# A change to a kernel

A Trainium2 kernel in Tile. Each change is traced through the code before it is run; then its result is given, and at the end why.

## The inputs

From the reference program:

~~~python
D_MODEL = 1024
BATCH = 1
SEQ = 1024
DEPTH = 1
CTX_LEN = 256
GRID_W = 64
RET_HEADS = 4
RET_DK = 128
RET_DV = 128
RET_QK = RET_HEADS * RET_DK
RET_V = RET_HEADS * RET_DV
DIFF_HEADS = 4
DIFF_HD = 64
DIFF_DV = 2 * DIFF_HD
DIFF_QK = DIFF_HEADS * 2 * DIFF_HD
DIFF_V = DIFF_HEADS * DIFF_DV
MIX_WIDTH = RET_V + DIFF_V
IN_COLS = 2 * RET_QK + 2 * RET_V + 2 * DIFF_QK + DIFF_V
D_FF = 2816
CONV_WIDTH = 3
CHUNK = 128
Q_BLOCK = 128
ROPE_BASE = 10000.0
EPS = 1e-6
GN_EPS = 1e-5
N_MOD = 6
kernel_name = "hybrid_retention_diffattn_dit_layer"
_drawn_inputs = setup_inputs
def setup_inputs(seed: int = 0) -> dict:
    key = jax.random.key(seed)
    ks = jax.random.split(key, 20)
    f32 = jnp.float32
    D = D_MODEL
    a = 5.0 + jnp.arange(RET_HEADS, dtype=f32)
    base_logit = jnp.log(2.0 ** a - 1.0)
    return {
        "x": jax.random.normal(ks[0], (BATCH, SEQ, D), f32),
        "c": jax.random.normal(ks[1], (BATCH, D), f32),
        "ctx": jax.random.normal(ks[2], (BATCH, CTX_LEN, D), f32),
        "c_ctx": jax.random.normal(ks[3], (D,), f32),
        "w_mod": jax.random.normal(ks[4], (DEPTH, D, N_MOD * D), f32) * (0.5 * D ** -0.5),
        "b_mod": jax.random.normal(ks[5], (DEPTH, N_MOD * D), f32) * 0.02,
        "norm1_g": 1.0 + 0.02 * jax.random.normal(ks[6], (DEPTH, D), f32),
        "w_in": jax.random.normal(ks[7], (DEPTH, D, IN_COLS), f32) * D ** -0.5,
        "ret_decay_logit": base_logit[None, None, :] + 0.1 * jax.random.normal(ks[8], (DEPTH, 2, RET_HEADS), f32),
        "ret_gn_g": 1.0 + 0.02 * jax.random.normal(ks[9], (DEPTH, 2, RET_V), f32),
        "diff_lambda": 0.1 * jax.random.normal(ks[10], (DEPTH, 4, DIFF_HD), f32),
        "diff_subln_g": 1.0 + 0.02 * jax.random.normal(ks[11], (DEPTH, DIFF_V), f32),
        "w_out": jax.random.normal(ks[12], (DEPTH, MIX_WIDTH, D), f32) * MIX_WIDTH ** -0.5,
        "norm2_g": 1.0 + 0.02 * jax.random.normal(ks[13], (DEPTH, D), f32),
        "w_up": jax.random.normal(ks[14], (DEPTH, D, 2 * D_FF), f32) * D ** -0.5,
        "conv_w": jax.random.normal(ks[15], (DEPTH, CONV_WIDTH, 2 * D_FF), f32) * CONV_WIDTH ** -0.5,
        "conv_b": 0.02 * jax.random.normal(ks[16], (DEPTH, 2 * D_FF), f32),
        "w_down": jax.random.normal(ks[17], (DEPTH, D_FF, D), f32) * D_FF ** -0.5,
        "final_g": 1.0 + 0.02 * jax.random.normal(ks[18], (D,), f32),
    }
def setup_inputs(seed=0):
    import zlib
    import numpy as np
    out = dict(_drawn_inputs(seed))
    spreads = {}
    factors = {'norm1_g': 6.214,
     'ret_gn_g': 8.0,
     'diff_lambda': 5.072,
     'diff_subln_g': 8.0,
     'norm2_g': 8.0,
     'conv_b': 8.0,
     'final_g': 2.903}
    for name, (base, spread) in spreads.items():
        noise = np.random.default_rng([zlib.crc32(name.encode()), seed]).standard_normal(out[name].shape)
        drawn = base * np.exp(spread * noise) if base else spread * noise
        out[name] = __import__('jax').numpy.asarray(drawn.astype(out[name].dtype))
    for name, factor in factors.items():
        out[name] = (out[name] * factor).astype(out[name].dtype)
    return out
~~~

## The kernel

This version passes the check below. Parts that the changes do not touch are left out, as marked.

~~~python
import itertools
from contextlib import ExitStack, nullcontext
import concourse.bass as bass
import concourse.tile as tile
from concourse import mybir
from concourse._compat import with_exitstack
F32 = mybir.dt.float32
F32R = mybir.dt.float32r
BF16 = mybir.dt.bfloat16
AF = mybir.ActivationFunctionType
ALU = mybir.AluOpType
AX = mybir.AxisListType
PSUM = bass.MemoryType.PSUM
DRAM = bass.MemoryType.DRAM
P = 128
D = 1024
KD = D // P
L = 1024
NT = L // P
LC = 256
NTC = LC // P
LK = LC + L
NKT = LK // P
H = 4
# ... lines 25 to 44 left out
K_K = K_M + 2 * P
NCONST = K_K + 2 * H
R_BMOD = 0
R_GN = 6144
R_FG = R_GN + 1024
R_DEC = R_FG + 1024
R_LAM = R_DEC + 8
TAIL = 2
GAP = 128
SPARE = (16, 4)
MOD_TICKS = 7
FIRST_LOADS = (22, 23, 25, 26, 28, 30)
OPS = dict(S="scores", M="least", E="exp", R="ratio", C="combine", T="turn", K="turned", V="values", O="out", Q="square", f="rstd", n="norm", Y="final", h="high", l="low")
TAU = dict(S0=0.6383, M0=1.1607, E0=1.3358, S1=0.0000, M1=0.2496, E1=0.5394, R=1.5264, C=1.9075, T0=2.7282, K0=2.9894, T1=2.0034, K1=2.3845, T2=2.5020, K2=2.8031, V0=3.2166, V1=3.3979, V2=3.4379, O=3.5960, Q=3.7453, f=4.1465, n=4.3243, Y=4.9985, h=5.1177, l=5.1770)
FORCE = (mybir.EngineType.PE, mybir.EngineType.DVE, mybir.EngineType.Activation, mybir.EngineType.SP)
def r32(ap):
    return ap.bitcast(F32)
@with_exitstack
def kernel_body(
# ... lines 64 to 74 left out
    w_out: bass.AP,
# ... lines 76 to 78 left out
):
# ... lines 80 to 82 left out
    edge = ctx.enter_context(tc.tile_pool(name="edge", bufs=1, side="right"))
    dr = ctx.enter_context(tc.tile_pool(name="dr", bufs=1, space=DRAM))
# ... lines 85 to 96 left out
    def rsqrt(out_ap, in_ap, mul, eps, n):
        nc.vector.tensor_scalar(out=out_ap, in0=in_ap, scalar1=mul, scalar2=eps, op0=ALU.mult, op1=ALU.add)
        return nc.gpsimd.tensor_tensor(out=out_ap, in0=out_ap, in1=mhalf[:, :n], op=ALU.pow).ins
    def in_order(start, engines=FORCE, end=None):
        last = {}
        for ins in nc.cur_bb.bb.instructions[start:end]:
            if ins.engine not in engines:
                continue
            if ins.engine in last:
                tc.add_manual_dep(ins, last[ins.engine].name, mybir.DependencyInfo(mybir.DependencyClass.NoSync, mybir.DependencyReason.DATA), reason="order")
            last[ins.engine] = ins
# ... lines 108 to 113 left out
    rqk_d = [dr.tile([P, NT, 4, P], F32, name=f"rqk{h}") for h in range(H)]
    kvg_d = [dr.tile([P, H, 4, 2, P], F32, name=f"kvg{g}") for g in range(NKT // 2)]
    ROW_KB, ROW_V, ROW_G, ROW_KF = 0, 1, 2, (3, 2)
    g1_d = dr.tile([P, D], F32, name="g1d")
    g2_d = dr.tile([P, D], F32, name="g2d")
    dq_d = [dr.tile([2, 64, 2, L], F32, name=f"dq{h}") for h in range(H)]
    dk_d = [dr.tile([2, 64, 2, LK], F32, name=f"dk{h}") for h in range(H)]
    dv_d = dr.tile([LK, 512], F32, name="dvd")
    x1_d = [dr.tile([P, D], F32, name=f"x1d{t}") for t in range(NT)]
    M = NF // 2
# ... lines 124 to 130 stand in the diff
    aload = ctx.enter_context(ExitStack())
    with ExitStack() as p1:
        pctx = p1.enter_context(ExitStack())
        late = p1.enter_context(ExitStack())
        wr = late.enter_context(tc.tile_pool(name="wr", bufs=2, side="right"))
        raws = ExitStack()
        xr = raws.enter_context(tc.tile_pool(name="xr", bufs=1, side="right"))
# ... lines 138 to 140 left out
        ps_a = psl.enter_context(tc.tile_pool(name="psa1", bufs=2, space=PSUM))
        pst = psx.enter_context(tc.tile_pool(name="pst1", bufs=3, space=PSUM))
        ps_b = psx.enter_context(tc.tile_pool(name="psb1", bufs=3, space=PSUM, side="right"))
        mm_tiles = [itertools.cycle([ps_a] * 2 + [ps_b] * 3)]
        def mm_tile(name):
            return next(mm_tiles[0]).tile([P, 512], F32, name=name, tag="mm")
# ... lines 147 to 158 left out
        def slice_load(src):
            n = next(n_slices)
            raw = raw_pools[n % len(raw_pools)]().tile([P, 2, 512], F32, name="raw")
            nc.sync.dma_start(out=raw, in_=src)
            pool = slice_pools[n % len(slice_pools)]()
            whi = pool.tile([P, 2, 512], F32R, name="whi")
            wlo = pool.tile([P, 2, 512], F32R, name="wlo")
            return raw, whi, wlo
        def split_slice(raw, whi, wlo):
            nc.scalar.copy(whi, raw)
            nc.vector.tensor_tensor(out=wlo, in0=raw, in1=r32(whi), op=ALU.subtract)
        def stream_parts(b):
            sl = []
            def load():
                kk = len(sl)
                sl.append(slice_load(w_in[b][:, 2 * kk : 2 * kk + 2, :]))
                return sl[-1]
# ... lines 176 to 178 left out
        def stream_block(b):
            get, load = stream_parts(b)
# ... lines 181 to 187 left out
        def load_rope(kind):
            rtab = rp.tile([P, 2, L], F32, name="rtab")
            nc.sync.dma_start(out=rtab, in_=rope[:, kind])
            return rtab
        def load_kvg(h, g, nm, r0, n, bufs=3):
# ... lines 193 to 211 left out
        class Step:
# ... lines 213 to 221 left out
            def first_state(self):
# ... lines 223 to 227 left out
                for c in range(NTC):
                    dst = rt.tile([P, P], F32, name="Sf")
# ... lines 230 to 249 left out
            def update(self, nxt):
                pu = pst.tile([P, P], F32, name="puf", tag="tr")
                mm(pu, self.kk, self.v, start=True, stop=True)
                nxt.S = rt.tile([P, P], F32, name="Sf")
                state_step(nxt.S, self.S, pu, self.h, 0)
# ... lines 255 to 281 left out
        def states_before():
# ... lines 283 to 285 left out
            def ask():
                if pairs:
                    waiting.append(load_kvg(*pairs.pop(0), "b", ROW_KB, 2, bufs=5))
# ... lines 289 to 291 left out
        def states_after(seq, waiting, ask):
            kv = ahead = prev = Sb = None
            for h, c in seq + [(None, None)]:
# ... lines 295 to 300 left out
                if cur is not None:
# ... lines 302 to 304 left out
                    if cc == 1:
                        prev = None
                        Sb = sb.tile([P, NT, P], F32, name="Sb") if hc < H - 1 else rt.tile([P, NT, P], F32, name="Sb", bufs=1)
                        Sbs.append(Sb)
                    dst = rt.tile([P, P], F32, name="S0", tag="Sf") if cc == 1 else Sb[:, NT - 1 if cc == 0 else cc - 3, :]
                    state_step(dst, prev, pu, hc, 1)
                    prev = dst
                if c is not None:
                    yield
        def context_keys(h):
            steps["ctx"] = load_kvg(h, 0, "c", ROW_V, 2, 1)
        def outputs():
            n_steps = H * NT
            for n in range(-2, n_steps + 4):
# ... lines 319 to 324 left out
                yield
                if 0 <= n < n_steps:
                    steps[n].output()
                yield
                if 0 <= n < n_steps and n % NT < NT - 1:
                    steps[n].update(steps[n + 1])
                if new and (n + 1) % NT == 0:
                    steps[n + 1].first_state()
                if 0 <= n + 2 < n_steps and (n + 2) % NT == 0:
                    context_keys((n + 2) // NT)
                if 0 <= n - 1 < n_steps:
                    steps[n - 1].gate()
                yield
        side = {"g": iter(()), "rate": 0.0, "due": 0.0}
        def tick():
            side["due"] += side["rate"]
            while side["due"] >= 1.0:
                side["due"] -= 1.0
                next(side["g"], None)
        def beside(g, rate, due=0.0):
            for _ in side["g"]:
                pass
            side.update(g=g, rate=rate, due=due)
        def natural(wget, lhs, tiles, finish):
            for t in tiles:
                pt = mm_tile("pn")
                for k in range(KD):
                    passes(pt, lhs(t, k), wget(k, 0, 512), k == 0, k == KD - 1)
                    tick()
                finish(t, pt)
        def store_to(dst, func=AF.Copy, scale=1.0, c0=0, center=False):
            def fin(t, pt):
                st = ev.tile([P, 4, P], F32, name="st", bufs=3)
                nc.scalar.activation(st.rearrange("p h e -> p (h e)"), pt, func, scale=scale)
                if center:
# ... lines 360 to 362 left out
                    nc.vector.tensor_tensor(out=st, in0=st, in1=mu.unsqueeze(2).to_broadcast([P, 4, P]), op=ALU.subtract)
                nc.sync.dma_start(out=dst(c0 + t), in_=st)
# ... lines 365 to 370 left out
        def decayed(xa, h, hf):
            o = er.tile([P, 4, 2, P], F32, name="xq", tag="xhl")
            for d in range(2):
                nc.gpsimd.tensor_tensor(out=o[:, :, d], in0=xa.rearrange("p (t l) -> p t l", l=P), in1=qd[:, h, d].unsqueeze(1).to_broadcast([P, 4, P]), op=ALU.mult)
            nc.sync.dma_start(out=rqk_d[h][:, 4 * hf : 4 * hf + 4, 2:4], in_=o)
        def split_store(src, dst):
            n = src.shape[-1]
            hl = er.tile([P, 2, 512], F32R, name="xhl")
            nc.scalar.copy(hl[:, 0, :n], src)
            nc.vector.tensor_tensor(out=hl[:, 1, :n], in0=src, in1=r32(hl[:, 0, :n]), op=ALU.subtract)
            newest["sp"] = nc.sync.dma_start(out=dst.rearrange("m p a l -> (m p) a l"), in_=r32(hl[:, :, :n])).ins
        def rotated(pt, dst, rtab, blk, scale, col0, h, hf):
            xa = er.tile([P, 512], F32, name="xa")
            xb = er.tile([P, 512], F32, name="xb")
            for q in range(P // blk):
                o = (q ^ 1) * blk
                nc.scalar.activation(xb[q * blk : (q + 1) * blk, :], pt[o : o + blk, :], AF.Copy, scale=scale)
            cs = rtab[:, 0, hf * 512 : (hf + 1) * 512]
            sn = rtab[:, 1, hf * 512 : (hf + 1) * 512]
            nc.vector.scalar_tensor_tensor(out=xa, in0=pt, scalar=scale, in1=cs, op0=ALU.mult, op1=ALU.mult)
# ... lines 391 to 407 left out
        def transposed(wget, dst, rtab, blk, scale, col0, order, nat=False, also=None):
            todo = []
            for h, hf in order:
# ... lines 411 to 416 left out
                xa = rotated(pt, dst, rtab, blk, scale, col0, h, hf)
# ... lines 418 to 455 left out
        def modulated2(i):
            acc = maccs.pop(i)
            if i in (0, 3):
                dst = g1_d if i == 0 else g2_d
# ... lines 460 to 478 left out
        with ExitStack() as p0:
            xp = p0.enter_context(tc.tile_pool(name="xp", bufs=1))
# ... lines 481 to 493 left out
            def row_sums(d):
                prs[d] = ps_b.tile([P, 512], F32, name="pr", tag="mm")
                raw = wts.pop(d)
# ... lines 497 to 536 left out
            wget, load = stream_parts(2)
# ... lines 538 to 546 left out
            def feature(d):
                raw = xraw[:, d, :]
# ... lines 549 to 566 left out
            def context_rows():
                raws.close()
                cp = pctx.enter_context(tc.tile_pool(name="cp", bufs=1, side="right", reuse_waits="tile"))
                cT.extend(cp.tile([P, KD, LC], F32R, name=f"cT{a}") for a in range(2))
# ... lines 571 to 581 left out
            raw, whi, wlo = load()
# ... lines 583 to 626 left out
            part = [pool.tile([P, 512], F32, name="pn", tag="mm") for pool in (ps_a, ps_a, ps_b, ps_b)]
            xc, halves2, n_pinned = [], second_half(), None
            squared = {1: (None, 4, 5), 2: (6, None, None), 3: (7, None, None)}
            for d in range(KD):
# ... lines 631 to 638 left out
                if d == 4:
                    n_pinned = len(nc.cur_bb.bb.instructions)
                    for t in range(NTC):
                        xc.append(xp.tile([P, D], F32, name=f"xc{t}"))
# ... lines 643 to 675 left out
        er = p1.enter_context(tc.tile_pool(name="er", bufs=2, reuse_waits="tile"))
        rp = p1.enter_context(tc.tile_pool(name="rp", bufs=1, reuse_waits="tile"))
        rc = late.enter_context(tc.tile_pool(name="rc", bufs=1, reuse_waits="tile"))
# ... lines 679 to 684 left out
        m2p = m2c.enter_context(tc.tile_pool(name="m2p", bufs=1, reuse_waits="tile"))
        raw_pools.append(lambda: m2p)
        slice_pools.append(lambda: m2p)
        rtab = load_rope(1)
# ... lines 689 to 701 left out
        with tc.tile_pool(name="rc0", bufs=1) as r0:
# ... lines 703 to 723 left out
            nc.scalar.activation(ez, ez, AF.Exp)
# ... lines 725 to 736 left out
            nc.scalar.activation(cd, lg, AF.Exp, scale=float(P))
            for h in range(H):
                for d in range(2):
                    l1 = lg[:, d * H + h : d * H + h + 1]
                    nc.scalar.activation(dec[:, h, d, :], dec[:, h, d, :], AF.Exp, scale=l1)
                    nc.vector.tensor_tensor(out=dec[:, h, d, :], in0=dec[:, h, d, :], in1=mk[:, d, :], op=ALU.mult)
                    nc.scalar.activation(qd[:, h, d, :], qd[:, h, d, :], AF.Exp, scale=l1)
                    nc.scalar.activation(kd[:, h, d : d + 1], kd[:, h, d : d + 1], AF.Exp, scale=l1)
        wg = stream_block(1)
        rtab = load_rope(0)
        natural(wg, ctx_lhs, range(NTC), context_decayed)
        transposed(wg, [q[:, :, 1] for q in rqk_d], rtab, 64, RET_SCALE, 0, by_head, True)
        wg = stream_block(0)
        transposed(wg, [q[:, :, 0] for q in rqk_d], rtab, 64, 1.0, 0, by_head, also=decayed)
        beside(iter(()), 0.0)
        raw_pools.pop()
        slice_pools.pop()
        pctx.close()
        m2c.close()
        rtx = p1.enter_context(ExitStack())
        sb = rtx.enter_context(tc.tile_pool(name="sb", bufs=H - 1, side="right", reuse_waits="tile"))
        rt = rtx.enter_context(tc.tile_pool(name="rt", bufs=2, side="right", reuse_waits="tile"))
        states = states_before()
        wg = stream_block(3)
        beside(states, 36 / 58, -2.5)
        natural(wg, lat_lhs, range(NT), store_to(kvg_row(ROW_G), func=AF.Silu, c0=NTC))
        wg = stream_block(6)
        beside(outputs(), 1.05, -12.0)
        natural(wg, lat_lhs, range(NT), store_to(dv_row, c0=NTC))
        rtab = load_rope(1)
        wg = stream_block(4)
        transposed(wg, dq_d, rtab, 32, -DIFF_SCALE, 0, by_head[: -TAIL - 2])
        mm_tiles[0] = itertools.cycle([ps_a])
        transposed(wg, dq_d, rtab, 32, -DIFF_SCALE, 0, by_head[-TAIL - 2 : -TAIL])
        beside(iter(()), 0.0)
        rtx.close()
        late.close()
        psx.close()
        def loads(name, bufs=1, **kw):
            return aload.enter_context(tc.tile_pool(name=name, bufs=bufs, side="right", reuse_waits="tile", **kw))
# ... lines 777 to 779 left out
        at0 = first_aT.enter_context(tc.tile_pool(name="at0", bufs=2, side="right", reuse_waits="tile"))
        pss = {m: loads(f"pss{m}", space=PSUM) for m in (1, 0)}
        n_units = NT * H
        units = {}
        class Unit:
            def __init__(self, i):
# ... lines 786 to 788 left out
                self.mt = al.tile([P, 2], F32, name="mt", bufs=3)
                self.s = al.tile([P, 2], F32, name="sa", bufs=5)
                self.pa, self.p, self.pt, self.aT = {}, {}, {}, None
            def scores(self, m):
                self.pa[m] = pss[m].tile([P, 1536], F32, name="pA")
                qs = slice(self.qt % 4 * P, (self.qt % 4 + 1) * P)
                for c0, c1 in ((0, 512), (512, 1024), (1024, LK)):
                    for i in range(2):
                        mm(self.pa[m][:, c0:c1], self.q[:, i, m, qs], self.k[:, m, c0:c1], start=(i == 0), stop=(i == 1))
            def least(self, m):
# ... lines 799 to 805 stand in the diff
                nc.vector.scalar_tensor_tensor(out=self.r, in0=self.r, scalar=self.s[:, 0:1], in1=nlam, op0=ALU.mult, op1=ALU.mult)
            def combine(self):
                nc.vector.scalar_tensor_tensor(out=self.p[0], in0=self.p[1], scalar=self.r, in1=self.p[0], op0=ALU.mult, op1=ALU.add)
            def turn(self, g):
                self.pt[g] = psa.tile([P, 4, P], F32, name="pt", tag="s", bufs=2)
                for i in range(min(4, NKT - 4 * g)):
                    nc.tensor.transpose(self.pt[g][:, i, :], self.p[0][:, (4 * g + i) * P : (4 * g + i + 1) * P], ident)
            def turned(self, g):
                if self.aT is None:
                    self.aT = (at if self.i > 1 else at0).tile([P, NKT, P], F32, name="aT")
                n = min(4, NKT - 4 * g)
                nc.scalar.copy(self.aT[:, 4 * g : 4 * g + n, :], self.pt[g][:, :n, :])
# ... lines 818 to 822 left out
            def out(self):
                self.o = at.tile([P, P], F32, name="oa")
                nc.scalar.copy(self.o, self.pv)
            def square(self):
                self.ss = at.tile([P, 1], F32, name="ssa")
                jk = at.tile([P, P], BF16, name="jka")
                nc.scalar.activation(jk, self.o, AF.Square, accum_out=self.ss)
                self.e = at.tile([P, 1], F32, name="e")
                nc.gpsimd.tensor_tensor(out=self.e, in0=self.s[:, 0:1], in1=self.s[:, 0:1], op=ALU.mult)
            def rstd(self):
                nc.vector.scalar_tensor_tensor(out=self.ss, in0=self.e, scalar=EPS * P, in1=self.ss, op0=ALU.mult, op1=ALU.add)
                self.pool_ins = nc.gpsimd.tensor_tensor(out=self.ss, in0=self.ss, in1=mhalf[:, :1], op=ALU.pow)
            def norm(self):
                nc.scalar.activation(self.o, self.o, AF.Copy, scale=self.ss)
            def final(self):
                self.y = yraw("y12" if self.qt < 4 else "y22", self.h)[:, self.qt % 4 * P : (self.qt % 4 + 1) * P]
                self.py = psa.tile([P, P], F32, name="pty", tag="s", bufs=2)
                nc.tensor.transpose(self.py, self.o, ident)
            def high(self):
                nc.scalar.activation(self.y, self.py, AF.Copy, scale=self.gain)
            def low(self):
                if self.qt == 3:
                    opb[self.h] = op_tile("b", self.h)
                    nc.scalar.copy(opb[self.h][:, 0, :], yraw("y12", self.h))
                    later.append(dict(out=opb[self.h][:, 1, :], in0=yraw("y12", self.h), in1=r32(opb[self.h][:, 0, :]), op=ALU.subtract))
                if self.qt == 7:
                    s2, y22, y12 = (yraw(n, self.h) for n in ("s2", "y22", "y12"))
# ... lines 850 to 855 left out
        def load(i):
            h, qt = divmod(i, NT)
            ms = ((1, 2), (0, 1)) if i == 0 else ((0, 2),)
            behind = iter(FIRST_LOADS if i == 0 else ())
            def spaced():
                n = next(behind, None)
                return nullcontext() if n is None else tc.issue_after(steps[n].pool_ins)
            if qt == 0:
                cur["k"] = ak[h % 2].tile([P, 2, LK], F32R, name="ks")
            if qt % 4 == 0:
                cur["q"] = (aq0, aq1)[qt // 4].tile([P, 2, 2, 4 * P], F32R, name="qhl")
            if qt % 4 == 0:
                for a in range(2):
                    with spaced():
                        nc.gpsimd.dma_start(out=cur["q"][a * 64 : (a + 1) * 64], in_=dq_d[h].rearrange("m p a l -> p a m l")[:, :, :, qt * P : (qt + 4) * P])
            if qt == 0:
                for m0, m1 in ms:
                    for a in range(2):
                        with spaced():
                            nc.gpsimd.dma_start(out=cur["k"][a * 64 : (a + 1) * 64, m0:m1], in_=dk_d[h].rearrange("m p a l -> p a m l")[:, a, m0:m1])
            if qt == 0:
                cur["v"] = av.tile([P, NKT, P], F32, name="va")
                nc.gpsimd.dma_start(out=cur["v"], in_=dv_d[:, h * P : (h + 1) * P].rearrange("(c p) e -> p c e", p=P))
            return dict(cur)
# ... lines 880 to 889 left out
        class LastQueries:
            def __init__(self, h, hf):
                self.h, self.hf = h, hf
                self.pt = ps_a.tile([P, 512], F32, name="pl", tag="mm")
                self.xa = er.tile([P, 512], F32, name="xa")
                self.xb = er.tile([P, 512], F32, name="xb")
# ... lines 896 to 909 left out
                self.hl = er.tile([P, 2, 512], F32R, name="xhl")
# ... lines 911 to 918 left out
            def rotated_on_gpsimd(self):
                for q in range(4):
                    nc.sync.dma_start(out=self.xb[q * 32 : (q + 1) * 32, :], in_=self.xa[(q ^ 1) * 32 : ((q ^ 1) + 1) * 32, :])
                self.hl = er.tile([P, 2, 512], F32R, name="xhl")
                done = []
                for o, a, b, op in (
                    (self.xa, self.xa, self.cs, ALU.mult),
                    (self.xb, self.xb, self.sn, ALU.mult),
                    (self.hl[:, 0, :], self.xa, self.xb, ALU.add),
                    (self.xa, self.xa, self.xb, ALU.add),
                    (self.hl[:, 1, :], self.xa, r32(self.hl[:, 0, :]), ALU.subtract),
                ):
                    done.append(nc.gpsimd.tensor_tensor(out=o, in0=a, in1=b, op=op).ins)
# ... lines 932 to 957 left out
        begin(2, "E1", "S0")
        in_order(start, FORCE[:3])
        last_sum = qb.rotated_on_gpsimd()
        qb.store()
        psl.close()
# ... lines 963 to 969 stand in the diff
        return [op_tile(tag, k, f"{name}{k}") for k in range(4)]
    PLACES = dict(s2=0, s3=2, y12=4, y22=6)
    raw_tiles = {}
    def yraw(n, k):
        key = n, k // 2
        if key not in raw_tiles:
# ... lines 976 to 1043 stand in the diff
        psa = p2.enter_context(tc.tile_pool(name="psa", bufs=1, space=PSUM, reuse_waits="tile"))
        start = len(nc.cur_bb.bb.instructions)
        order = sorted(TAU.items(), key=lambda it: it[1] % 1.0)
        for n in range(n_units + 8):
            if 2 < n < n_units:
                units[n] = Unit(n)
                vars(units[n]).update(fore[n])
            for op, t in order:
# ... lines 1052 to 1060 stand in the diff
                ak.append(loads("ak1"))
            if n + 3 < n_units:
                with tc.issue_after(units[n - 5].pool_ins.ins) if n >= 5 else nullcontext():
                    fore.append(load(n + 3))
        in_order(start)
        tc.add_manual_dep(last_sum, units[0].pool_ins.ins.name, mybir.DependencyInfo(mybir.DependencyClass.NoSync, mybir.DependencyReason.DATA), reason="order")
    while later:
        next_op()
    aload.close()
    wrS.close()
    ctx_r = ctx.enter_context(ExitStack())
    wst = ctx_r.enter_context(tc.tile_pool(name="wst", bufs=2, side="right"))
    wop = ctx_r.enter_context(tc.tile_pool(name="wop", bufs=6, side="right"))
    def split_op(src):
        hi = wop.tile([P, 4, P], F32R, name="whi")
        lo = wop.tile([P, 4, P], F32R, name="wlo")
        nc.scalar.copy(hi, src)
        nc.vector.tensor_tensor(out=lo, in0=src, in1=r32(hi), op=ALU.subtract)
        return hi, lo
    def raw_load(name, src, pool=None):
        o = (pool or wst).tile([P, KD, P], F32, name=name)
        nc.sync.dma_start(out=o, in_=src)
# ... lines 1083 to 1089 left out
    x1hp = rawp.enter_context(tc.tile_pool(name="x1h", bufs=1, side="right"))
    rwp = rawp.enter_context(tc.tile_pool(name="rwp", bufs=1, side="right"))
    x1lS = ExitStack()
    x1lp = x1lS.enter_context(tc.tile_pool(name="x1l", bufs=1, side="right"))
    xo = x1lS.enter_context(tc.tile_pool(name="xo", bufs=1, side="right"))
    x1 = [(x1lp if t < 4 else x1hp).tile([P, D], F32, name=f"x1_{t}") for t in range(NT)]
    raw0 = rwp.tile([P, KD, 512], F32, name="raw0")
# ... lines 1097 to 1106 left out
    def turned(hf, d, raw, on_act):
        pt = turn_tile[0]()
        for i in range(4):
            nc.tensor.transpose(pt[:, i * P : (i + 1) * P], x1[4 * hf + i][:, d * P : (d + 1) * P], ident)
        if on_act:
            nc.scalar.activation(raw, pt, AF.Identity, scale=m2[:, 1, d : d + 1], bias=m2[:, 0, d : d + 1])
        else:
            nc.vector.tensor_scalar(out=raw, in0=pt, scalar1=m2[:, 1, d : d + 1], scalar2=m2[:, 0, d : d + 1], op0=ALU.mult, op1=ALU.add)
    def split_to(src, tt, c):
        nc.scalar.copy(tt[c][:, 0, :], src)
        nc.vector.tensor_tensor(out=tt[c][:, 1, :], in0=src, in1=r32(tt[c][:, 0, :]), op=ALU.subtract)
    def turned0():
        for d in range(KD):
            turned(0, d, raw0[:, d, :], d % 2 == 0)
            split_to(raw0[:, d, :], (B11, B21)[d // 4], d % 4)
            yield
    NPRE = 3
    NSUM = 2
    def up_load(j):
        return raw_load("wra", w_up[j]), raw_load("wrb", w_up[j + NF], third_b if j == NSUM else None)
    def sums_in_place(a, b):
        a1, a2, b1, b2 = a[:, 0:4, :], a[:, 4:8, :], b[:, 0:4, :], b[:, 4:8, :]
        nc.gpsimd.tensor_tensor(out=b1, in0=b1, in1=b2, op=ALU.add)
        nc.gpsimd.tensor_tensor(out=a1, in0=b1, in1=a1, op=ALU.subtract)
        nc.gpsimd.tensor_tensor(out=a2, in0=a2, in1=a1, op=ALU.subtract)
    C = 512
    left, right = slice(0, C), slice(C, D)
    with ExitStack() as p3:
        psr = p3.enter_context(tc.tile_pool(name="psr", bufs=1, space=PSUM, side="right", reuse_waits="tile"))
        pso = p3.enter_context(tc.tile_pool(name="pso", bufs=1, space=PSUM, reuse_waits="tile"))
        def others(name):
            return [(psr if r < 2 else pso).tile([P, C], F32, name=f"{name}{r}", tag=f"o{r}") for r in range(4)]
        def out_product(ps, r, y, w, first):
            rs = slice(r * P, (r + 1) * P)
            for k in range(4):
                passes(ps, (y[k][:, 0, rs], y[k][:, 1, rs]), (w[k][:, 0, :], w[k][:, 1, :]), first and k == 0, k == 3, not first)
                tick()
        def to_x1(t, cols, ps):
            nc.vector.tensor_tensor(out=x1[t][:, cols], in0=ps, in1=x1[t][:, cols], op=ALU.add)
        def split_into(o, src):
            nc.scalar.copy(o[:, 0, :], src)
            nc.vector.tensor_tensor(out=o[:, 1, :], in0=src, in1=r32(o[:, 0, :]), op=ALU.subtract)
        def c_ops(n):
            o = [wst.tile([P, 2, C], F32R, name=n, tag=("wra", "wrb")[k % 2]) for k in range(4)]
            for k in range(4):
                split_into(o[k], yraw(n, k))
            return o
# ... lines 1154 to 1160 stand in the diff
            for k in range(4):
                split_into(o[k], srcs[k])
            return o
        for r in range(2):
            psr.tile([P, C], F32, name="spare", tag=f"o{r}")
        chain = [psr.tile([P, C], F32, name=f"oc{r}", tag=f"c{r}") for r in (3, 0, 1, 2)]
        chain = chain[1:] + chain[:1]
        for r in range(4):
            out_product(chain[r], r, a_ops, u_ops, True)
# ... lines 1170 to 1180 stand in the diff
            to_x1(r, left, other[r])
        t1o = split_all("v", "t1o", t1raw)
        s1o = split_all("a", "s1o", [yraw("s2", k) for k in range(4)])
# ... lines 1184 to 1200 stand in the diff
        t4o = split_all("v", "t4o", t4raw)
        B11 = [op_tile("r", k, f"B11{k}") for k in range(4)]
        B21 = [op_tile("r", 4 + k, f"B21{k}") for k in range(4)]
        turn_tile = [lambda c=itertools.cycle(range(2)): psr.tile([P, 512], F32, name="pt3", tag=f"o{next(c)}")]
        beside(turned0(), 0.5, -3.0)
        for r in range(4):
            out_product(chain[r], r, s3o, t3o, False)
# ... lines 1208 to 1210 left out
        raws = [up_load(j) for j in range(NSUM)]
        sums_in_place(*raws[0])
        for r in (3, 0, 1, 2):
            out_product(chain[r], r, y22o, t4o, False)
            to_x1(4 + r, left, chain[r])
            scaled = norm2(4 + r)
        with tc.issue_after(scaled):
            sums_in_place(*raws[1])
        beside(iter(()), 0.0)
    x1lS.close()
    ctx_t = ctx.enter_context(ExitStack())
    cmb = ctx_t.enter_context(tc.tile_pool(name="cmb", bufs=1, reuse_waits="tile"))
    psA = ctx_r.enter_context(tc.tile_pool(name="psA", bufs=4, space=PSUM, reuse_waits="tile"))
    psB = ctx_r.enter_context(tc.tile_pool(name="psB", bufs=2, space=PSUM, reuse_waits="tile"))
    pstS = ExitStack()
    pst = pstS.enter_context(tc.tile_pool(name="pst3", bufs=2, space=PSUM, side="right", reuse_waits="tile"))
    turn_tile[0] = lambda: pst.tile([P, 512], F32, name="pt3", tag="tr")
    T1, B22, T2, T3, T4 = (op_tiles(tag, n) for tag, n in (("b", "T1"), ("a", "B22"), ("u", "T2"), ("w", "T3"), ("v", "T4")))
    tmpS = ExitStack()
    tmpT = tmpS.enter_context(tc.tile_pool(name="tmpT", bufs=1, side="right"))
    def turned1():
        def less(o, a, b):
            nc.vector.tensor_tensor(out=o, in0=a, in1=b, op=ALU.subtract)
        for c in range(4):
            r12 = tmpT.tile([P, 512], F32, name="r12", bufs=2)
            turned(1, c, r12, True)
            b11 = raw0[:, c, :]
            less(b11, r12, b11)
            yield
            r22 = tmpT.tile([P, 512], F32, name="r22")
            turned(1, c + 4, r22, True)
            split_to(b11, T1, c)
            split_to(r22, B22, c)
            less(r12, r22, r12)
            less(b11, r22, b11)
            split_to(r12, T3, c)
            yield
        for c in range(4):
            b11, b21 = raw0[:, c, :], raw0[:, c + 4, :]
            split_to(b11, T2, c)
            less(b21, b21, b11)
            split_to(b21, T4, c)
            yield
    def bank(name, pool=None):
        return (next(bank_cycle) if pool is None else pool).tile([P, 512], F32, name=name, tag="bank")
    def first_sum(chain, second):
        ua = cmb.tile([P, L], F32, name="ua", bufs=2)
        nc.scalar.copy(ua[:, :512], chain)
        nc.vector.tensor_tensor(out=ua[:, :512], in0=second, in1=ua[:, :512], op=ALU.add)
        return ua
    def combined(j):
        a, b = raws.pop(0)
        a1, a2, b1, b2 = a[:, 0:4, :], a[:, 4:8, :], b[:, 0:4, :], b[:, 4:8, :]
        if j < NSUM:
            s3 = cmb.tile([P, 4, P], F32, name="cmb", bufs=3)
            nc.gpsimd.tensor_tensor(out=s3, in0=b2, in1=a1, op=ALU.subtract)
            return dict(p3=a2, p4=b2, p5=b1, p6=a1, p7=s3)
        s1, s2, s3 = [cmb.tile([P, 4, P], F32, name="cmb", bufs=3) for _ in range(3)]
        nc.gpsimd.tensor_tensor(out=s1, in0=b1, in1=b2, op=ALU.add)
        nc.gpsimd.tensor_tensor(out=s2, in0=s1, in1=a1, op=ALU.subtract)
        nc.gpsimd.tensor_tensor(out=s3, in0=a1, in1=b1, op=ALU.subtract)
        nc.gpsimd.tensor_tensor(out=b1, in0=a2, in1=s2, op=ALU.subtract)
        return dict(p1=a1, p2=a2, p3=b1, p4=b2, p5=s1, p6=s2, p7=s3)
    chain, second, first, fifth, third = {}, {}, {}, {}, {}
    ops = [combined(j) for j in range(NSUM)]
# ... lines 1276 to 1282 stand in the diff
        second[j] = bank("second", psB)
        product(second[j], early[j][1], B21, True)
        if j < 2:
            split_ahead += [split_op(ops[i][("p5", "p3")[j]]) for i in range(NSUM)]
            first[j] = first_sum(chain[j], second[j])
    pstS.close()
    psC = ctx_r.enter_context(tc.tile_pool(name="psC", bufs=2, space=PSUM, side="right"))
    for j, pool in enumerate((psA, psC)):
        fifth[j] = bank("fifth", pool)
        product(fifth[j], split_ahead[j], T1, True)
    for j, pool in enumerate((psB, psC)):
        third[j] = bank("third", pool)
        product(third[j], split_ahead[NSUM + j], B22, True)
    beside(iter(()), 0.0)
# ... lines 1297 to 1299 left out
    with ExitStack() as p4:
        up = p4.enter_context(tc.tile_pool(name="up", bufs=2, side="right", reuse_waits="tile"))
        def conv_tap(i, idx):
            return cl[:, COL_CW + i * 44 + idx : COL_CW + i * 44 + idx + 1]
        def conv_middle(u, idx):
            t = up.tile([P, L], F32, name="tconv", bufs=4)
            nc.scalar.activation(t, u, AF.Identity, scale=conv_tap(1, idx), bias=cl[:, COL_CB + idx : COL_CB + idx + 1])
# ... lines 1307 to 1311 left out
        third_b = p4.enter_context(tc.tile_pool(name="third_b", bufs=1, side="right", reuse_waits="tile"))
        raws.append(up_load(NSUM))
# ... lines 1314 to 1331 left out
        class Block:
# ... lines 1333 to 1340 left out
            def split(self, *ps):
                for p in ps:
                    self.halves[p] = split_op(self.ops[p])
            def op(self, p):
                if p not in self.halves:
                    self.split(p)
                return self.halves.pop(p)
# ... lines 1348 to 1485 left out
        for m in range(2):
            pa = flat(raw_load("wra", a_d[0][m].rearrange("p c (a b) -> p (c a) b", b=P)))
# ... lines 1488 to 1500 left out
    with ExitStack() as p5:
        dop = p5.enter_context(tc.tile_pool(name="dop", bufs=2, side="right", reuse_waits="tile"))
        fin = p5.enter_context(tc.tile_pool(name="fin", bufs=1, side="right", reuse_waits="tile"))
        wres = p5.enter_context(tc.tile_pool(name="wres", bufs=1, reuse_waits="tile"))
        slots = itertools.cycle(("wra", "wrb"))
        def a_pair(i, m, n=2, alone=False):
            raw = raw_load(next(slots), a_d[i][m].rearrange("p c (a b) -> p (c a) b", b=P)) if n == 2 else wst.tile([P, KD, P], F32, name=next(slots))
            if n == 1:
                nc.sync.dma_start(out=raw[:, 0:4, :], in_=a_d[i][m][:, 0, :].rearrange("p (a b) -> p a b", b=P))
            raw = flat(raw)[:, : n * C]
# ... lines 1511 to 1516 left out
        def less(o, a, b):
            nc.vector.tensor_tensor(out=o, in0=a, in1=b, op=ALU.subtract)
# ... lines 1519 to 1522 left out
        W = {}
# ... lines 1524 to 1547 left out
        def add_to(pd, r, c):
            for t in range(4):
                dst = acc[4 * r + t][:, halves[c]]
# ... lines 1551 to 1555 left out
        def gated(t, c, src=None, xt=None):
            if xt is None:
                xt = x1_half(t, c)
            dst = acc[t][:, halves[c]]
            nc.vector.tensor_tensor(out=dst, in0=dst if src is None else src, in1=g2bc[:, halves[c]], op=ALU.mult)
            nc.vector.tensor_tensor(out=dst, in0=dst, in1=xt, op=ALU.add)
# ... lines 1562 to 1577 left out
        for m in range(M):
            s2, s1 = a_pair(1, m)
            t1 = split1(W[m, 0, 0])
# ... lines 1581 to 1592 left out
        for m in range(M):
            s3, s4 = a_pair(2, m)
# ... lines 1595 to 1611 left out
        def right_half(t, o):
            dst = acc[t][:, C:]
            nc.vector.tensor_tensor(out=dst, in0=o, in1=dst, op=ALU.add)
            squared(t, 1)
        def gained(r):
            dst = acc[r][:, C:]
# ... lines 1618 to 1716 left out
~~~

## The check

Each version is built for the chip and then run in the instruction-level simulator with its race detector on. The run must end, and the outputs must be finite and agree with the reference within bounds. A version can fail by a data race, a semaphore race, a deadlock, NaN or inf, wrong values, a read of memory that it has not written, or a refusal by the build. The simulator fills memory that was never written with NaN and refuses most reads of bytes that still belong to an earlier tile. Tile gives a tile its slot at its first write; tiles of one tag take their slots in the order in which the code first writes them, while other ready work may be reordered; a deadlock over slots is found when the kernel is built.

## Change 1, to the kernel above

~~~diff
--- before.py
+++ after.py
@@ -124,7 +124,8 @@
     a_d = [[dr.tile([P, 2, 512], F32, name=f"ad{i}_{m}") for m in range(M)] for i in range(3)]
     a_d.append([dr.tile([P, 2, 512], F32, name=f"ad3_{m}") for m in range((M + 1) // 2)])
     yr_d = [dr.tile([P, H, 2, 512], F32, name="yrd0"), dr.tile([P, H, 512], F32, name="yrd1")]
-    wt_d = {b: [dr.tile([P, 512], F32, name=f"wtd{b}{c}") for c in range(4)] for b in ("t1", "t2", "t3", "t4")}
+    wt_d = {b: [dr.tile([P, 512], F32, name=f"wtd{b}{c}") for c in range(4)] for b in ("w11", "t1", "t2", "t3", "t4")}
+    w2_d = [dr.tile([P, 2, 512], F32, name=f"w2d{c}") for c in range(4)]
     m2 = kp.tile([P, 2, KD], F32, name="m2")
     nlam = kp.tile([P, 1], F32, name="nlam")
     subg = kp.tile([P, H], F32, name="subg")
@@ -799,7 +800,7 @@
                 nc.vector.tensor_reduce(out=self.mt[:, m : m + 1], in_=self.pa[m][:, :LK], axis=AX.X, op=ALU.min)
             def exp(self, m):
                 self.p[m] = al.tile([P, LK], F32, name=f"p{m}")
-                nc.scalar.activation(self.p[m], self.pa[m][:, :LK], AF.Exp, scale=-1.0, bias=self.mt[:, m : m + 1], accum_out=self.s[:, m : m + 1])
+                self.exp_ins = nc.scalar.activation(self.p[m], self.pa[m][:, :LK], AF.Exp, scale=-1.0, bias=self.mt[:, m : m + 1], accum_out=self.s[:, m : m + 1]).ins
             def ratio(self):
                 self.r = al.tile([P, 32], F32, name="r")[:, 0:1]
                 nc.vector.reciprocal(self.r, self.s[:, 1:2])
@@ -963,7 +964,7 @@
     ctx_y = ctx.enter_context(ExitStack())
     opp = ctx_y.enter_context(tc.tile_pool(name="opp", bufs=1, reuse_waits="tile"))
     wrS = ExitStack()
-    wrp = wrS.enter_context(tc.tile_pool(name="wrp", bufs=2, reuse_waits="tile"))
+    wrp = wrS.enter_context(tc.tile_pool(name="wrp", bufs=7, reuse_waits="tile"))
     def op_tile(tag, k, name=None):
         return opp.tile([P, 2, 512], F32R, name=name or f"op{tag}{k}", tag=f"{tag}{k}")
     def op_tiles(tag, name):
@@ -976,68 +977,37 @@
             raw_tiles[key] = opp.tile([P, 2, 512], F32, name=f"{n}{k // 2}", tag=f"r{PLACES[n] + k // 2}")
         return raw_tiles[key][:, k % 2, :]
     opb, later = {}, []
-    u_ops, v_ops, w_ops, a_ops = {}, {}, {}, {}
-    def weight_blocks():
+    u_ops, v_ops, a_ops = {}, {}, {}
+    def first_weights():
+        srcs = [(u_ops, "u", c, wt_d["w11"][c]) for c in range(4)] + [(v_ops, "v", c, w2_d[c][:, 0, :]) for c in range(4)]
+        raws = []
         for k in range(4):
             a_ops[k] = op_tile("a", k, "y11o")
             nc.gpsimd.dma_start(out=a_ops[k], in_=yr_d[0][:, k])
         for k in range(0, 4, 2):
             yraw("s3", k)
             nc.sync.dma_start(out=raw_tiles["s3", k // 2], in_=yr_d[1][:, k : k + 2])
-        g1 = opp.tile([P, D], F32, name="g1", tag="r1")
-        nc.sync.dma_start(out=g1, in_=g1_d)
-        raws = {}
-        blocks = {"w11": (0, 0), "w21": (0, 4), "w12": (1, 0), "w22": (1, 4)}
-        def load(c, *names):
-            for n in names:
-                half, k = blocks[n]
-                raws[c, n] = wrp.tile([P, 512], F32, name=n, bufs=1 if n == "w22" else 2)
-                nc.sync.dma_start(out=raws[c, n], in_=w_out[half][:, k + c, :])
-        def op(o, a, b, f):
-            nc.gpsimd.tensor_tensor(out=o, in0=a, in1=b, op=f)
-        def split(o, raw, a, b, f):
-            op(o[:, 0, :], a, b, f)
+        yield
+        for i in range(len(srcs) + 3):
+            if i < len(srcs):
+                raws.append(wrp.tile([P, 512], F32, name="woraw"))
+                nc.sync.dma_start(out=raws[-1], in_=srcs[i][3])
+            if i < 4:
+                s3 = yraw("s3", i)
+                for a in range(2):
+                    part = r32(a_ops[i][:, a, :])
+                    later.append(dict(out=s3, in0=(part, s3)[a], in1=(s3, part)[a], op=(ALU.subtract, ALU.add)[a]))
             yield
-            op(raw, a, b, f)
-            yield
-            op(o[:, 1, :], raw, r32(o[:, 0, :]), ALU.subtract)
-            yield
-        def kept(n, c, o, a, b):
-            op(o, a, b, ALU.subtract)
-            nc.sync.dma_start(out=wt_d[n][c], in_=o)
-        load(0, "w11", "w21", "w12", "w22")
-        for k in range(4):
-            for a in range(2):
-                s3, part = yraw("s3", k), r32(a_ops[k][:, a, :])
-                op(s3, *((part, s3, ALU.subtract) if a == 0 else (s3, part, ALU.add)))
+            if i >= 3:
+                ops, tag, c, _ = srcs[i - 3]
+                o = ops[c] = op_tile(tag, c)
+                nc.scalar.copy(o[:, 0, :], raws[i - 3])
+                later.append(dict(out=o[:, 1, :], in0=raws[i - 3], in1=r32(o[:, 0, :]), op=ALU.subtract))
                 yield
-        for c in range(4):
-            if c < 3:
-                load(c + 1, "w11", "w21", "w12")
-            w11, w21, w12, w22 = (raws[c, n] for n in ("w11", "w21", "w12", "w22"))
-            ga, gb = g1[:, :512], g1[:, 512:]
-            u_ops[c], v_ops[c], w_ops[c] = (op_tile(t, c, n) for t, n in (("u", "w11o"), ("v", "w21o"), ("w", "w22o")))
-            yield from split(u_ops[c], w11, w11, ga, ALU.mult)
-            yield from split(v_ops[c], w21, w21, ga, ALU.mult)
-            op(w12, w12, gb, ALU.mult)
-            yield
-            yield from split(w_ops[c], w22, w22, gb, ALU.mult)
-            kept("t1", c, w11, w12, w11)
-            yield
-            kept("t3", c, w12, w22, w12)
-            yield
-            kept("t2", c, w22, w22, w11)
-            yield
-            kept("t4", c, w21, w21, w22)
-            if c < 3:
-                load(c + 1, "w22")
-            yield
     def next_op():
         if later:
             nc.gpsimd.tensor_tensor(**later.pop(0))
-        else:
-            next(prep, None)
-    prep = weight_blocks()
+    prep = first_weights()
     with ExitStack() as p2:
         gap = p2.enter_context(tc.tile_pool(name="gap", bufs=1, reuse_waits="tile")).tile([P, GAP], F32, name="gap")
         at = p2.enter_context(tc.tile_pool(name="at", bufs=2, reuse_waits="tile"))
@@ -1052,9 +1022,10 @@
                 u = n - int(t)
                 if 0 <= u < n_units and (u, op) not in begun:
                     units[u].run(op)
-                if op == "f" and 5 <= n < n_units + 4:
+                if op == "f" and 4 <= n < n_units + 4:
+                    next(prep, None)
                     with tc.issue_after(units[u].pool_ins.ins):
-                        for _ in range(3):
+                        for _ in range(1 + (n > 18)):
                             next_op()
             if n == 5:
                 first_aT.close()
@@ -1154,7 +1125,7 @@
         def raw_sums(n, tag):
             o = [wop.tile([P, C], F32, name=n, tag=tag) for _ in range(4)]
             for k in range(4):
-                nc.sync.dma_start(out=o[k], in_=wt_d[n][k])
+                nc.sync.dma_start(out=o[k], in_=wt_d[n][k] if n in wt_d else w2_d[k][:, 1, :])
             return o
         def split_all(tag, name, srcs):
             o = op_tiles(tag, name)
@@ -1170,11 +1141,13 @@
             to_x1(r, left, chain[r])
         t2raw = raw_sums("t2", "whi")
         t1raw = raw_sums("t1", "wlo")
-        s2o = c_ops("s2")
+        with tc.issue_after(units[n_units - 1].exp_ins):
+            s2o = c_ops("s2")
         t2o = split_all("u", "t2o", t2raw)
-        for k in range(4):
-            for a in range(2):
-                nc.gpsimd.tensor_tensor(out=yraw("s2", k), in0=yraw("s2", k), in1=r32(a_ops[k][:, a, :]), op=ALU.add)
+        with tc.issue_after(units[n_units - 1].pool_ins.ins):
+            for k in range(4):
+                for a in range(2):
+                    nc.gpsimd.tensor_tensor(out=yraw("s2", k), in0=yraw("s2", k), in1=r32(a_ops[k][:, a, :]), op=ALU.add)
         other = others("os")
         for r in range(4):
             out_product(other[r], r, opb, v_ops, True)
@@ -1184,17 +1157,18 @@
         for r in range(4):
             out_product(chain[r], r, s2o, t2o, False)
             to_x1(r, right, chain[r])
-        t3raw = raw_sums("t3", "whi")
+        w22o = split_all("w", "w22o", raw_sums("w22", "whi"))
+        t3raw = raw_sums("t3", "wlo")
         s4o = split_all("b", "s4o", [yraw("y12", k) for k in range(4)])
         other = others("of")
         for r in range(4):
             out_product(other[r], r, s1o, t1o, True)
             to_x1(4 + r, right, other[r])
-        t4raw = raw_sums("t4", "wlo")
+        t4raw = raw_sums("t4", "whi")
         s3o = c_ops("s3")
         t3o = split_all("u", "t3o", t3raw)
         for r in range(4):
-            out_product(other[r], r, s4o, w_ops, False)
+            out_product(other[r], r, s4o, w22o, False)
             to_x1(r, right, other[r])
             norm2(r)
         y22o = split_all("a", "y22o", [yraw("y22", k) for k in range(4)])
@@ -1276,7 +1250,7 @@
     split_ahead = []
     warm2 = tmpT.tile([P, 64], F32, name="warm2")
     nc.scalar.activation(warm2[:, 0:1], nlam, AF.Silu)
-    beside(turned1(), 0.36, 0.0)
+    beside(turned1(), 0.4, -1.2)
     for j in range(NPRE):
         chain[j] = bank("chain", psA)
         product(chain[j], early[j][0], B11, True)
~~~

### Trace

1. The hunks in order.
 - Hunk at 124: `wt_d` gains key `"w11"` (4 DRAM tiles `[P, 512]`), and a new list `w2_d` of 4 DRAM tiles `[P, 2, 512]` appears.
 - Hunk at 799: `exp` keeps its instruction as `self.exp_ins`.
 - Hunk at 963: `wrp` goes from `bufs=2` to `bufs=7`.
 - Hunk at 976: `weight_blocks` becomes `first_weights`. The loads from `w_out`, the tile `g1` (tag `r1`), the products with `g1`, the `kept` stores to `wt_d["t1".."t4"]` and `w_ops` go; loads from `wt_d["w11"]` and `w2_d[c][:, 0, :]` into `woraw` come, with a scalar copy and a deferred subtract.
 - Hunk at 1052: `prep` is stepped once per `f`, from n = 4; `next_op` runs once or twice.
 - Hunk at 1154: `raw_sums` reads `wt_d[n]` or `w2_d[k][:, 1, :]`.
 - Hunk at 1170: two `issue_after` blocks. Hunk at 1184: `w22o`, and the wop tags of `t3` and `t4` swap. Hunk at 1276: the side rate becomes 0.4, start -1.2.

2. The `exp_ins` hunk. `.ins` is taken of the activation's return value, as `rsqrt` takes it of a tensor_tensor. Its consumer is `tc.issue_after(units[n_units - 1].exp_ins)`. Unit 31 runs exp for m = 0 and m = 1, and the last call to run wins; both are on ScalarE, and `c_ops` makes scalar copies later in the text. The edge points backwards, and nothing that exp of unit 31 waits for depends on those copies, so no cycle comes from it.

3. Space of `wrp`. Before: `w11`, `w21`, `w12` at 2 buffers each and `w22` at 1, each 512 × 4 = 2048 bytes, so 7 × 2048 = 14336 bytes. After: a single tag `woraw` with 7 buffers, 14336 bytes. No growth.

4. Does the generator finish inside the loop? `prep` yields once, then once for each of i = 0, 1, 2 and twice for each of i = 3..10 (the branches `i < len(srcs)` and `i >= 3`), where the first yield is unconditional. That is 1 + 3 + 16 = 20 yields, so step 21 ends it. The `f` condition holds for n = 4..35, which gives 32 steps. At n = 4, int(4.1465) = 4 gives u = 0, and at n = 35 u = 31, so `units[u]` exists. The generator runs out, and `u_ops` and `v_ops` are full before `out_product(chain[r], r, a_ops, u_ops, True)`.

5. Could a `woraw` slot be reused while a deferred subtract still wants it? The eighth load (i = 7) takes the slot of `raws[0]`. Steps: n = 4 issues the first DMAs; n = 5, 6, 7, 8 are i = 0..3 and push two s3 entries each; n = 9 copies `raws[0]` and pushes its subtract. `low` of unit 3 runs at n = 8, after `f` in the order (0.177 against 0.1465), and pushes one `opb` entry. The queue is then 8 s3 entries, opb, subtract 0. Pops run one per n from n = 5, so subtract 0, tenth in line, is issued at n = 14. Then i = 4 falls at n = 10, i = 5 at 12, i = 6 at 14 and i = 7 at 16. The reuse at n = 16 follows the reader at n = 14 in the code. No slot fault.

6. Who orders the s3 entries? Each does `s3 = part0 - s3`, then `s3 = s3 + part1`, popped in order; the pushes are made after the `a_ops` and `s3` DMAs. Tile tracks the dependences. Operands are SBUF and GpSimd is never given PSUM, so they are legal. The queue drains in `while later: next_op()` before `wrS.close()`.

7. Now the source of the new loads. `srcs` holds `wt_d["w11"][c]` for u and `w2_d[c][:, 0, :]` for v, read by `nc.sync.dma_start(out=raws[-1], in_=srcs[i][3])`. Which instruction writes those DRAM tiles? `w2_d` is a name that the first hunk creates. Its mentions in the diff are the declaration, the entry of `srcs`, and `w2_d[k][:, 1, :]` in `raw_sums`. One is a declaration and the others are reads.

8. Could a left-out line write it? The parts left out are untouched, and the version before the change has no `w2_d`, so no untouched line can name it. The hunk offsets also leave no room for an unprinted hunk: +1 after the first, still +1 at 799 and 963, -30 after the block at 976, -29 after the loop hunk and at 1170, -27 at 1184, -26 at 1276. Each offset equals the sum of the printed additions and removals. `w2_d` therefore has no writer at all.

9. The removed side. In the old text the products with `g1` and the line `nc.sync.dma_start(out=wt_d[n][c], in_=o)` in `kept` filled `t1`, `t2`, `t3`, `t4`. The new text has no `kept`, and no printed line writes `wt_d`. `raw_sums("t2", "whi")` and `raw_sums("t1", "wlo")` still read them. The declared intent is that some earlier phase puts the `g1`-scaled weights and their sums into DRAM, but that phase is absent from this diff. `g1_d` is no longer read in the replaced block, and the weights in `w_out` are no longer loaded there.

10. First trip followed. At n = 5, i = 0: the DMA reads `wt_d["w11"][0]`, 128 × 512 floats with no write before it in the printed code. At i = 4 (n = 10) the DMA reads `w2_d[0][:, 0, :]`, certainly unwritten. The simulator holds NaN there; if the read were let through, the scalar copy would put NaN into `v_ops[0]` and `out_product(other[r], r, opb, v_ops, True)` into `x1`. The read of unwritten DRAM comes before any such arithmetic, so it is the first event on every schedule.

11. Remaining hunks. `split_all("w", "w22o", raw_sums("w22", "whi"))`: `"w22"` is not a key of `wt_d`, so it reads `w2_d[k][:, 1, :]`, unwritten too. The `whi` and `wlo` tags have 6 buffers for 4 tiles each, and the swap puts `t3` on `wlo` after `t1` and `t4` on `whi` after `w22`, each read by its split earlier in the text. The `w` tag is later taken again by T3 after `w22o` is used. `beside(turned1(), 0.4, -1.2)` changes placement only, and whatever is unconsumed is drained by `beside(iter(()), 0.0)`.

12. Weighing. Slots, space, counts and edges close. The fault left is that `w2_d`, and on the printed lines the `wt_d` tiles too, are read with no writer. It does not depend on the schedule. The forecast is a failure by a read of never-written memory, with NaN as its consequence if that read is not itself stopped.

Verdict before the run: it reads memory that it has not written, or goes out of bounds (chance of passing: 3 in 100).

### Result

The version produced NaN or inf.

~~~text
NonfiniteError: wtdw110_144 has 65536 nan elements, 100%
~~~

## Why change 1 failed

Another version passed the same check. Against the failing version (the hunks that bear on the fault; 2 others are left out):

~~~diff
--- before.py
+++ after.py
@@ -51,6 +51,7 @@
 R_LAM = R_DEC + 8
 TAIL = 2
 GAP = 128
+PREP_RATE, PREP_DUE = 0.4, -8.0
 SPARE = (16, 4)
 MOD_TICKS = 7
 FIRST_LOADS = (22, 23, 25, 26, 28, 30)
@@ -337,15 +338,53 @@
                     steps[n - 1].gate()
                 yield
         side = {"g": iter(()), "rate": 0.0, "due": 0.0}
+        along = {"g": iter(()), "rate": 0.0, "due": 0.0}
         def tick():
-            side["due"] += side["rate"]
-            while side["due"] >= 1.0:
-                side["due"] -= 1.0
-                next(side["g"], None)
+            for one in (side, along):
+                one["due"] += one["rate"]
+                while one["due"] >= 1.0:
+                    one["due"] -= 1.0
+                    next(one["g"], None)
         def beside(g, rate, due=0.0):
             for _ in side["g"]:
                 pass
             side.update(g=g, rate=rate, due=due)
+        def weight_blocks():
+            shared = rp.tile([P, 2, 2, 512], F32, name="g1", tag="rtab")
+            g1 = shared[:, 0]
+            nc.sync.dma_start(out=g1.rearrange("p n e -> p (n e)"), in_=g1_d)
+            blocks = {}
+            def load(c, i):
+                t = blocks[c, i] = shared[:, 1] if c % 2 > i else er.tile([P, 2, 512], F32, name=f"w{i}x", tag="xhl")
+                nc.sync.dma_start(out=t, in_=w_out[:, :, 4 * i + c, :].rearrange("n p e -> p n e"))
+            def gated(t, dst, src):
+                nc.gpsimd.tensor_tensor(out=t, in0=t, in1=g1, op=ALU.mult)
+                nc.gpsimd.dma_start(out=dst, in_=src)
+            def less(n, c, o, a, b):
+                nc.gpsimd.tensor_tensor(out=o, in0=a, in1=b, op=ALU.subtract)
+                nc.gpsimd.dma_start(out=wt_d[n][c], in_=o)
+            load(0, 0)
+            load(0, 1)
+            for c in range(4):
+                wa, wb = blocks[c, 0], blocks[c, 1]
+                yield
+                gated(wa, wt_d["w11"][c], wa[:, 0, :])
+                if c == 0:
+                    load(1, 0)
+                yield
+                gated(wb, w2_d[c], wb)
+                yield
+                t1, t2, t4 = (er.tile([P, 512], F32, name=n, tag=tag) for n, tag in (("t1", "xa"), ("t2", "xb"), ("t4", "xa")))
+                less("t1", c, t1, wa[:, 1, :], wa[:, 0, :])
+                yield
+                less("t3", c, wa[:, 1, :], wb[:, 1, :], wa[:, 1, :])
+                yield
+                less("t2", c, t2, wb[:, 1, :], t1)
+                yield
+                less("t4", c, t4, wb[:, 0, :], t2)
+                for n, i in ((c + 1, 1), (c + 2, 0)):
+                    if n < 4:
+                        load(n, i)
         def natural(wget, lhs, tiles, finish):
             for t in tiles:
                 pt = mm_tile("pn")
@@ -760,10 +799,13 @@
         states = states_before()
         wg = stream_block(3)
         beside(states, 36 / 58, -2.5)
+        along.update(g=weight_blocks(), rate=PREP_RATE, due=PREP_DUE)
         natural(wg, lat_lhs, range(NT), store_to(kvg_row(ROW_G), func=AF.Silu, c0=NTC))
         wg = stream_block(6)
         beside(outputs(), 1.05, -12.0)
         natural(wg, lat_lhs, range(NT), store_to(dv_row, c0=NTC))
+        for _ in along["g"]:
+            pass
         rtab = load_rope(1)
         wg = stream_block(4)
         transposed(wg, dq_d, rtab, 32, -DIFF_SCALE, 0, by_head[: -TAIL - 2])
~~~

The message names `wtdw110`, that is `wt_d["w11"][0]`, all 128 × 512 = 65536 elements NaN. The change declares `"w11"` and `w2_d`, and `first_weights` loads them with `nc.sync.dma_start(out=raws[-1], in_=srcs[i][3])`. It also deletes `weight_blocks`, whose `kept` was the only printed writer of `wt_d`. Nothing writes the new tiles, so the second step of `prep` (n = 5, i = 0) likely makes the first such read and meets the NaN fill.

The repair adds a new `weight_blocks` in the first phase. `gated` stores the gated blocks to `wt_d["w11"]` and `w2_d`; `less` stores t1 to t4. `along.update(...)` with `PREP_RATE` starts it, and `for _ in along["g"]` drains it before the attention phase reads those tiles. That is a cure: the scaled weights and their differences now exist.

The original passing kernel had no reads of `wt_d["w11"]` or `w2_d`: it loaded the blocks from `w_out`, scaled them in place, and `kept` filled t1 to t4 before `raw_sums` read them.

The deciding rule comes from the check's text, NaN in memory never written, and the message reports it as nonfinite data. A chip would be harmed too (not run): the code would multiply whatever those DRAM bytes hold instead of gated weights.

The trace in hindsight. The cause was right, but the reported class was not: step 12 forecast a stop for "a read of never-written memory" and kept NaN as a consequence, while the check reported NaN in the DRAM tile itself. Steps 7 to 10 decided it: no writer for `w2_d`, none printed for `wt_d`, and the first load at n = 5, the tile the message names. The 20 yields against 32 calls, subtract 0 at n = 14 against reuse at n = 16, and the offsets +1, -30, -29, -27, -26 recount correctly. Step 9 rested on printed lines alone for `wt_d`; the message settles it for `w11`. For t1 to t4 and `w2_d` no run shows it, but the repair adds writers for all of them.

To carry over. When a change moves a precomputation into DRAM tiles and deletes the block that filled them, find the store for every new or kept DRAM name before its first load; here the fault was reported as NaN in the source tile, not as a refused read.
